# Weight sums T1 and T3 of the seven-product multiply moved from the vector engine to accumulating DMAs, with new slot rotation, load order, semaphores and GpSimd order

A Trainium2 kernel in raw Bass, reviewed for correctness before it was run.

## The reference

~~~python
import math
import jax, jax.numpy as jnp
from jax import lax
import numpy as np
D_MODEL = 2048
BATCH = 1
SEQ = 512
DEPTH = 1
CHUNK = 64
D_MIX = D_MODEL
SB_HEADS = 8
SB_HEAD_DIM = 128
D_SB = SB_HEADS * SB_HEAD_DIM
POOL_WINDOWS = (2, 4, 8, 16)
POOL_GROUPS = len(POOL_WINDOWS)
D_POOL = D_MIX - D_SB
POOL_GROUP = D_POOL // POOL_GROUPS
D_IN = 4 * D_SB + 2 * D_POOL
Q_BLOCK = 128
EPS = 1e-6
kernel_name = "hybrid_stickbreak_pool_block"
def _rmsnorm(x, gain):
    x32 = x.astype(jnp.float32)
    y = x32 * lax.rsqrt(jnp.mean(x32 * x32, axis=-1, keepdims=True) + EPS)
    return (y * gain.astype(jnp.float32)).astype(x.dtype)
def _stick_breaking(q, k, v):
    b, h, s, dh = q.shape
    nb = s // Q_BLOCK
    scale = 1.0 / math.sqrt(dh)
    k_pos = jnp.arange(s, dtype=jnp.int32)
    q_blocks = q.reshape(b, h, nb, Q_BLOCK, dh).transpose(2, 0, 1, 3, 4)
    starts = jnp.arange(nb, dtype=jnp.int32) * Q_BLOCK
    def block(args):
        q_blk, start = args
        q_pos = start + jnp.arange(Q_BLOCK, dtype=jnp.int32)
        z = jnp.einsum('bhqd,bhkd->bhqk', q_blk, k,
                       preferred_element_type=jnp.float32) * scale
        mask = k_pos[None, :] < q_pos[:, None]
        log_keep = jnp.where(mask, jax.nn.log_sigmoid(-z), 0.0)
        log_after = lax.cumsum(log_keep, axis=3, reverse=True) - log_keep
        a = jnp.where(mask, jnp.exp(jax.nn.log_sigmoid(z) + log_after), 0.0)
        return jnp.einsum('bhqk,bhkd->bhqd', a.astype(v.dtype), v)
    out = lax.map(block, (q_blocks, starts))
    return out.transpose(1, 2, 0, 3, 4).reshape(b, h, s, dh)
def _multiscale_pool(u, w_pool, pool_scale):
    b, s, _ = u.shape
    u32 = u.astype(jnp.float32)
    c = jnp.cumsum(u32, axis=1)
    t = jnp.arange(s, dtype=jnp.int32)
    outs = []
    for g, w in enumerate(POOL_WINDOWS):
        sl = slice(g * POOL_GROUP, (g + 1) * POOL_GROUP)
        cg = c[:, :, sl]
        lag = jnp.pad(cg[:, :s - w], ((0, 0), (w, 0), (0, 0)))
        count = jnp.minimum(t + 1, w).astype(jnp.float32)[None, :, None]
        mixed = (cg - lag) / count - u32[:, :, sl]
        outs.append(jnp.einsum('bsc,cd->bsd', mixed, w_pool[g].astype(jnp.float32)))
    y = jnp.concatenate(outs, axis=-1) * pool_scale.astype(jnp.float32)
    return y.astype(u.dtype)
def setup_inputs(seed: int = 0) -> dict:
    key = jax.random.key(seed)
    ks = jax.random.split(key, 8)
    x = jax.random.normal(ks[0], (BATCH, SEQ, D_MODEL), jnp.float32)
    pre_norm_gain = 1.0 + 0.05 * jax.random.normal(ks[1], (DEPTH, D_MODEL), jnp.float32)
    w_in = jax.random.normal(ks[2], (DEPTH, D_MODEL, D_IN), jnp.float32) * D_MODEL ** -0.5
    w_pool = jax.random.normal(ks[3], (DEPTH, POOL_GROUPS, POOL_GROUP, POOL_GROUP), jnp.float32) * POOL_GROUP ** -0.5
    pool_scale = 1.0 + 0.1 * jax.random.normal(ks[4], (DEPTH, D_POOL), jnp.float32)
    w_out = jax.random.normal(ks[5], (DEPTH, D_MIX, D_MODEL), jnp.float32) * D_MIX ** -0.5
    post_norm_gain = 1.0 + 0.05 * jax.random.normal(ks[6], (DEPTH, D_MODEL), jnp.float32)
    return {"x": x, "pre_norm_gain": pre_norm_gain, "w_in": w_in, "w_pool": w_pool,
            "pool_scale": pool_scale, "w_out": w_out, "post_norm_gain": post_norm_gain}
def reference(x, pre_norm_gain, w_in, w_pool, pool_scale, w_out, post_norm_gain):
    b, s, _ = x.shape
    split_at = [D_SB, 2 * D_SB, 3 * D_SB, 4 * D_SB, 4 * D_SB + D_POOL]
    h = x
    for layer in range(DEPTH):
        hn = _rmsnorm(h, pre_norm_gain[layer])
        proj = jnp.einsum('bsd,de->bse', hn, w_in[layer])
        q, k, v, g_a, u_b, g_b = jnp.split(proj, split_at, axis=-1)
        def heads(t):
            return t.reshape(b, s, SB_HEADS, SB_HEAD_DIM).transpose(0, 2, 1, 3)
        y_a = _stick_breaking(heads(q), heads(k), heads(v))
        y_a = y_a.transpose(0, 2, 1, 3).reshape(b, s, D_SB) * jax.nn.silu(g_a)
        y_b = _multiscale_pool(u_b, w_pool[layer], pool_scale[layer]) * jax.nn.silu(g_b)
        mix = jnp.concatenate([y_a, y_b], axis=-1)
        out = jnp.einsum('bse,ed->bsd', mix, w_out[layer])
        h = h + _rmsnorm(out, post_norm_gain[layer])
    return h
_drawn_inputs = setup_inputs
def setup_inputs(seed=0):
    import zlib
    import numpy as np
    out = dict(_drawn_inputs(seed))
    spreads = {}
    factors = {}
    for name, (base, spread) in spreads.items():
        noise = np.random.default_rng([zlib.crc32(name.encode()), seed]).standard_normal(out[name].shape)
        drawn = base * np.exp(spread * noise) if base else spread * noise
        out[name] = __import__('jax').numpy.asarray(drawn.astype(out[name].dtype))
    for name, factor in factors.items():
        out[name] = (out[name] * factor).astype(out[name].dtype)
    return out
~~~

## The kernel before

This version passed the check below.

Parts that the change does not touch are left out, as marked.

~~~python
from contextlib import ExitStack
import concourse.bass as bass
from concourse import mybir
F32 = mybir.dt.float32
F32R = mybir.dt.float32r
ACT = mybir.ActivationFunctionType
ALU = mybir.AluOpType
AX_X = mybir.AxisListType.X
P = 128
BANK = 512
SEQ = 512
D = 2048
KT = D // P
HEADS = 8
HD = 128
D_SB = HEADS * HD
GROUPS = 4
WINDOWS = (2, 4, 8, 16)
MAX_WINDOW = WINDOWS[-1]
TT = SEQ // P
CHUNK = 2048
KC = CHUNK // BANK
KK = KT // KC
PER_HEAD = 5
HEAD_CHUNKS = PER_HEAD * HEADS
OUT_CHUNKS = (D // BANK) * KK
SCALE = float(HD) ** -0.5
EPS = 1e-6
WIDTH = [SEQ - P * b for b in range(TT)]
START = [0, BANK, 2 * BANK, BANK + WIDTH[1]]
TRI_COLS = sum(WIDTH)
PRODUCTS = 7
A11, R1, S2, S4, S3, A12, A22 = range(PRODUCTS)
HALF = SEQ // 2
KH = KT // 2
OPERAND = KH * HALF
QUARTER = KH * P
UNITS = HEAD_CHUNKS // 2
UNIT_KINDS = PER_HEAD
LAST_UNIT = UNITS - 1
V_STEPS = KT
V_ORDER = [k + half for k in range(KH) for half in (0, KH)]
STEPS = V_STEPS + PRODUCTS * UNITS
RAW_SLOTS = 7
HI_SLOTS = 3
X_SLOTS = 4
ROLE = [[2, 6, 0, 4, 3, 5, 1]]
for _u in range(1, UNITS):
    _r = ROLE[-1]
    ROLE.append([_r[0], _r[4], _r[5], _r[2], _r[1], _r[3], _r[6]])
OUT_KK = (0, 2, 3, 1)
MIX_ORDER = (0, 1, 2, 3, 8, 9, 10, 11, 12, 13, 4, 5, 6, 14, 15, 7)
OUT_HALVES = 2 * OUT_CHUNKS
ROW_HALVES = 2 * TT
OUT_SLOTS = 4
def step_of(u, p):
    return V_STEPS + PRODUCTS * u + p
def half_slot(j):
    return ROLE[LAST_UNIT][j % RAW_SLOTS]
def slot_turns():
    landed = [0] * RAW_SLOTS
    turn = {}
    def lands(key, slot):
        landed[slot] += 1
        turn[key] = 16 * landed[slot]
    for i in range(1, V_STEPS):
        lands(("v", i), i % RAW_SLOTS)
    for u in range(UNITS):
        for p in (0, 4, 3, 5):
            lands((u, p), ROLE[u][p])
    for j in range(OUT_HALVES + ROW_HALVES):
        lands(("half", j), half_slot(j))
    return turn
TURN = slot_turns()
def hybrid_layer(nc, xT, x, pre_gain, w_v, w_heads, w_pool, pool_scale, w_out, post_gain, out):
    with ExitStack() as ctx:
        def sb(name, shape, dt=F32, scope=ctx):
            return scope.enter_context(nc.sbuf_tensor(name, shape, dt))
        def sem(name):
            return ctx.enter_context(nc.semaphore(name))
        rstd_dram = nc.dram_tensor("rstd_dram", (SEQ,), F32, kind="Internal").ap()
        with ExitStack() as early:
            fill = sb("fill", [P, P], scope=early)
        a_hi = sb("a_hi", [P, PRODUCTS * OPERAND], F32R)
        with ExitStack() as early:
            sb("x_rows_pad", [P, 3 * OPERAND], scope=early)
            x_rows = sb("x_rows", [P, TT * D], scope=early)
        a_lo = sb("a_lo", [P, PRODUCTS * OPERAND], F32R)
        mix = sb("mix", [P, KT * SEQ])
        with ExitStack() as heads:
            raw = sb("raw", [P, RAW_SLOTS * QUARTER], scope=heads)
        with ExitStack() as heads:
            raw_lo = sb("raw_lo", [P, RAW_SLOTS * QUARTER], F32R, heads)
            post_gain_rows = sb("post_gain_rows", [P, D], scope=heads)
        sb("raw_kept", [P, RAW_SLOTS * QUARTER])
        w_hi = sb("w_hi", [P, HI_SLOTS * QUARTER], F32R)
        neg_tri = sb("neg_tri", [P, P], F32R)
        neg_ones = sb("neg_ones", [P, P], F32R)
# ... lines 99 to 151 left out
        ps = ctx.enter_context(nc.psum_tensor("ps", [P, 8 * BANK], F32))
# ... lines 153 to 155 left out
        Y = 3
        ACC = 4
        POOL = 6
        V_BANK = ((ACC, ACC + 1, 2, 0), (1, Y, POOL, POOL + 1))
# ... lines 160 to 162 left out
        def rows_bank(dc, s):
            return bank((ACC if dc % 2 == 0 else 0) + s)
        gain_loaded = sem("gain_loaded")
        scale_loaded = sem("scale_loaded")
        rows_gain_loaded = sem("rows_gain_loaded")
        x_loaded = [sem(f"x_loaded{i}") for i in range(V_STEPS)]
        w0_loaded = [sem(f"w0_loaded{i}") for i in range(2)]
        raw_loaded = [sem(f"raw_loaded{i}") for i in range(RAW_SLOTS)]
        x_rows_loaded = [sem(f"x_rows_loaded{i}") for i in range(TT)]
        wp_loaded = sem("wp_loaded")
        out_stored = sem("out_stored")
        x_hi_done = sem("x_hi_done")
        x_split = sem("x_split")
        w0_hi_done = sem("w0_hi_done")
        w0_split = sem("w0_split")
        w_hi_done = sem("w_hi_done")
        w_split = sem("w_split")
        w_summed = sem("w_summed")
        step_done = sem("step_done")
        v_rows_done = sem("v_rows_done")
        v_drained = sem("v_drained")
        squared = sem("squared")
        ms_ready = sem("ms_ready")
        rstd_ready = sem("rstd_ready")
        rstd_sent = sem("rstd_sent")
        rstd_spread = sem("rstd_spread")
        rstd_col_loaded = sem("rstd_col_loaded")
        hn_done = sem("hn_done")
        a_summed = sem("a_summed")
        a_hi_done = sem("a_hi_done")
        a_split = sem("a_split")
        pool_const = sem("pool_const")
        vec_const = sem("vec_const")
        copied = sem("copied")
        combined = sem("combined")
        qk_hi_done = sem("qk_hi_done")
        qk_ready = sem("qk_ready")
# ... lines 200 to 202 left out
        z_ln = sem("z_ln")
        softplus_done = sem("softplus_done")
        softplus_masked = sem("softplus_masked")
        softplus_hi = sem("softplus_hi")
        softplus_ready = sem("softplus_ready")
# ... lines 208 to 211 left out
        logits_done = sem("logits_done")
        weights_exp = sem("weights_exp")
        weights_masked = sem("weights_masked")
        weights_hi = sem("weights_hi")
        weights_ready = sem("weights_ready")
# ... lines 217 to 244 left out
        POOL_CONSTS = 4
        FINAL_PIECES = 2
# ... lines 247 to 249 left out
        def mix_tile(k):
            return mix[:, k * SEQ:(k + 1) * SEQ]
        def raw_slot(t, slot):
            return t[:, slot * QUARTER:(slot + 1) * QUARTER]
        def hi_slot(g):
            return w_hi[:, g % HI_SLOTS * QUARTER:(g % HI_SLOTS + 1) * QUARTER]
        def step_slot(g):
            if g < V_STEPS:
                return g % RAW_SLOTS
            return ROLE[(g - V_STEPS) // PRODUCTS][(g - V_STEPS) % PRODUCTS]
        def out_weights(t, t3, slot):
            if slot == OUT_SLOTS - 1:
                return t3[:, :]
            return t[:, (4 + slot) * OPERAND:(5 + slot) * OPERAND]
        def unit_chunks(u):
            i, r = u // UNIT_KINDS, u % UNIT_KINDS
            h0, h1 = 2 * i, 2 * i + 1
# ... lines 267 to 272 left out
        def unit_tiles(u):
# ... lines 274 to 278 left out
            if r == 1:
                return mix_tile(HEADS + h0), mix_tile(HEADS + h1)
            return mix_tile(h), mix_tile(HEADS + h)
        def p0_copy(u):
            return work[:, 0:HALF] if u % UNIT_KINDS == 0 else unit_tiles(u)[0][:, 0:HALF]
        block = ctx.enter_context(nc.Block())
        @block.sync
        def _(sp):
# ... lines 287 to 296 left out
            def load_v(i):
                if i >= RAW_SLOTS:
                    sp.wait_ge(step_done, i - RAW_SLOTS + 1)
                slot = i % RAW_SLOTS
                sp.dma_start(raw_slot(raw, slot).rearrange("p (g c) -> p g c", g=2),
                             v_weights(i)).then_inc(raw_loaded[slot], 16)
            load_x(0)
            for g in range(2):
                sp.dma_start(raw[:, g * BANK:(g + 1) * BANK],
                             w_v[g * KK][:, 0:BANK]).then_inc(w0_loaded[g], 16)
            for i in (1, 2, 3):
                load_x(i)
                load_v(i)
                load_x_rows(i - 1)
            load_x_rows(3)
            for i in (4, 5, 6):
                load_x(i)
                load_v(i)
            sp.dma_start(pool_scale_col[:, :], pool_scale).then_inc(scale_loaded, 16)
            for i in range(7, V_STEPS):
                load_x(i)
                load_v(i)
            def load_b(u, p):
                n1, n2 = unit_chunks(u)
                n = n1 if p in (0, 5) else n2
                a = QUARTER if p in (3, 5) else 0
                slot = ROLE[u][p]
                sp.dma_start(raw_slot(raw, slot),
                             w_heads[n][:, a:a + QUARTER]).then_inc(raw_loaded[slot], 16)
            def load_wp(z):
                sp.dma_start(wp_raw[:, :], w_pool[z]).then_inc(wp_loaded, 16)
            for p, last in ((0, 9), (4, 10), (3, 11), (5, 12)):
                sp.wait_ge(step_done, last + 1)
                load_b(0, p)
            for u in range(LAST_UNIT):
                i, r = u // UNIT_KINDS, u % UNIT_KINDS
                if r == 3:
                    sp.wait_ge(y_done, 2 * i + 1)
                    load_wp(2 * i)
                for p, freed in ((0, 0), (4, 1), (3, 2), (5, 3)):
                    sp.wait_ge(step_done, step_of(u, freed) + 1)
                    if r == 3 and p == 5:
                        sp.wait_ge(pool_done, 2 * i + 1)
                        load_wp(2 * i + 1)
                    load_b(u + 1, p)
            def load_half(j):
                slot = half_slot(j)
                if j < OUT_HALVES:
                    src = w_out[KK * (j // 2 // KK) + OUT_KK[j // 2 % KK]]
                    b = j % 2
                else:
                    src, b = x[(j - OUT_HALVES) // 2], j % 2
                sp.dma_start(raw_slot(raw, slot),
                             src[:, b * QUARTER:(b + 1) * QUARTER]).then_inc(raw_loaded[slot], 16)
            for j in range(RAW_SLOTS):
                sp.wait_ge(step_done, step_of(LAST_UNIT, j) + 1)
                load_half(j)
            sp.dma_start(post_gain_rows[:, :],
                         post_gain.partition_broadcast(P)).then_inc(rows_gain_loaded, 16)
            for j in range(RAW_SLOTS, OUT_HALVES + RAW_SLOTS):
# ... lines 357 to 367 left out
        @block.scalar
        def _(act):
            act.dma_start(pre_gain_col[:, :], pre_gain).then_inc(gain_loaded, 16)
            act.preload_act_table_set("natural_log_exp_and_others")
            def x_hi_of(i):
                k = V_ORDER[i]
                act.wait_ge(x_loaded[i], 16)
                if i >= X_SLOTS:
                    act.wait_ge(step_done, i - X_SLOTS + 1)
                act.activation(x_hi[i % X_SLOTS][:, :], mix_tile(k), ACT.Copy,
                               scale=pre_gain_col[:, k:k + 1]).then_inc(x_hi_done, 1)
            def w_hi_of(g):
                u, p = (g - V_STEPS) // PRODUCTS, (g - V_STEPS) % PRODUCTS
                slot = step_slot(g)
                if g < V_STEPS:
                    act.wait_ge(raw_loaded[slot], TURN["v", g])
                elif p in (0, 3, 5):
                    act.wait_ge(raw_loaded[slot], TURN[u, p])
                else:
                    act.wait_ge(w_summed, 4 * u + (1, 2, 6, 4).index(p) + 1)
                if g >= HI_SLOTS:
                    act.wait_ge(step_done, g - HI_SLOTS + 1)
                act.activation(hi_slot(g), raw_slot(raw, slot), ACT.Copy).then_inc(w_hi_done, 1)
            def square_of(s):
                rows = x_rows[:, s * D:(s + 1) * D]
                act.wait_ge(x_rows_loaded[s], 16)
                act.activation(rows, rows, ACT.Square, accum_out=ss_col[:, s:s + 1]).then_inc(squared, 1)
            def pairs(t, q, half, tok):
                k = half * KH + 2 * q
                return t[:, k * SEQ:(k + 2) * SEQ].rearrange(
                    "p (k t) -> p k t", k=2)[:, :, tok * HALF:(tok + 1) * HALF]
            def operand(t, op, q):
                a = op * OPERAND + 2 * q * HALF
                return t[:, a:a + 2 * HALF]
            def split3(t):
                return t.rearrange("p (k t) -> p k t", k=2)
            def a_hi_of(q, op):
                dst = operand(a_hi, op, q)
                if op in (A11, A12, A22):
# ... lines 407 to 409 left out
                    return
                act.wait_ge(a_summed, 4 * q + (R1, S2, S3, S4).index(op) + 1)
                if op == S3:
                    act.activation(split3(dst), pairs(mix, q, 0, 1), ACT.Copy).then_inc(a_hi_done, 1)
# ... lines 414 to 416 left out
            def v_drain(g, s):
                if (s, g) == (TT - 1, 1):
                    act.wait_ge(step_done, V_STEPS)
                else:
                    act.wait_ge(v_rows_done, 2 * s + g + 1)
# ... lines 422 to 428 left out
            act.wait_ge(w0_loaded[0], 16)
            act.activation(w_hi[:, 0:BANK], raw[:, 0:BANK], ACT.Copy).then_inc(w0_hi_done, 1)
            act.wait_ge(w0_loaded[1], 16)
            act.activation(w_hi[:, BANK:2 * BANK], raw[:, BANK:2 * BANK], ACT.Copy).then_inc(w_hi_done, 1)
            for i in (1, 2, 3):
                x_hi_of(i)
# ... lines 435 to 468 left out
            def copy_out(u, p):
                act.wait_ge(step_done, step_of(u, p) + 1)
                src = product_bank(step_of(u, p))
                if p == 0:
                    if u % UNIT_KINDS in (2, 4):
                        act.wait_ge(v_ready, u // UNIT_KINDS * 2 + u % UNIT_KINDS // 2)
                    act.activation(p0_copy(u), src, ACT.Copy).then_inc(copied, 1)
                elif p == 1:
# ... lines 477 to 498 left out
            def softplus_hi_of(h):
                act.wait_ge(softplus_masked, 2 * h + 2)
                if h % 2 == 1:
                    act.wait_ge(pool_done, h + 1)
                act.activation(tri_hi[:, :], tri[:, :], ACT.Copy).then_inc(softplus_hi, 1)
            def weights_exp_of(h):
                act.wait_ge(logits_done, h + 1)
                act.activation(tri[:, :], scores, ACT.Exp).then_inc(weights_exp, 1)
            def weights_hi_of(h):
                act.wait_ge(weights_masked, 2 * h + 2)
                act.activation(tri_hi[:, :], tri[:, :], ACT.Copy).then_inc(weights_hi, 1)
            def v_hi_of(h):
# ... lines 511 to 539 left out
            def mix_hi_of(k):
                act.wait_ge(step_done, step_of(LAST_UNIT, k // 4) + 1)
                if k < HEADS:
                    act.wait_ge(y_free, k + 1)
                else:
                    act.wait_ge(pool_free, k - HEADS + 1)
                act.activation(a_hi[:, k * SEQ:(k + 1) * SEQ], mix_tile(k), ACT.Copy).then_inc(mix_hi_done, 1)
            def o_hi_of(n):
                if n < OUT_SLOTS - 1:
                    act.wait_ge(step_done, step_of(LAST_UNIT, 4 + n) + 1)
                elif n == OUT_SLOTS - 1:
                    act.wait_ge(y_done, HEADS)
                else:
                    act.wait_ge(o_chunk_done, n - OUT_SLOTS + 1)
                for b in range(2):
                    j = 2 * n + b
                    act.wait_ge(raw_loaded[half_slot(j)], TURN["half", j])
                    act.activation(out_weights(a_hi, o_hi3, n % OUT_SLOTS)[:, b * QUARTER:(b + 1) * QUARTER],
                                   raw_slot(raw, half_slot(j)), ACT.Copy).then_inc(o_hi_done, 1)
            for u in range(UNITS):
                i, r = u // UNIT_KINDS, u % UNIT_KINDS
# ... lines 561 to 658 left out
            def rows_square(s, dc):
                n = TT * dc + s
                if dc == 3:
                    act.wait_ge(rows_done, 3 * 3 + s + 1)
                elif s == TT - 1:
                    act.wait_ge(o_chunk_done, KK * (dc + 1))
                else:
# ... lines 666 to 670 left out
            for n in range(2, OUT_CHUNKS - KK):
                if n + 2 < OUT_CHUNKS - 1 and n > 1:
                    if n + 2 >= OUT_SLOTS:
                        o_hi_of(n + 2)
# ... lines 675 to 681 left out
                rows_square(s, TT - 1)
        @block.vector
        def _(dve):
            dve.memset(neg_half[:, :], -0.5).then_inc(vec_const, 1)
            dve.memset(ones_col[:, :], 1.0).then_inc(vec_const, 1)
            VEC = 2
            def x_lo_of(i):
                k = V_ORDER[i]
                dve.wait_ge(x_hi_done, i + 1)
                dve.scalar_tensor_tensor(x_lo[i % X_SLOTS][:, :], mix_tile(k), pre_gain_col[:, k:k + 1],
                                         x_hi[i % X_SLOTS][:, :].bitcast(F32),
                                         ALU.mult, ALU.subtract).then_inc(x_split, 1)
            def w_lo_of(g):
                dve.wait_ge(w_hi_done, g + 1)
                slot = step_slot(g)
                dve.tensor_tensor(raw_slot(raw_lo, slot), raw_slot(raw, slot), hi_slot(g).bitcast(F32),
                                  ALU.subtract).then_inc(w_split, 1)
            def w_sum(u, p):
                def landed(at):
                    dve.wait_ge(raw_loaded[ROLE[u][at]], TURN[u, at])
                if p == 1:
                    dve.wait_ge(step_done, step_of(u - 1, 4) + 1 if u else 14)
                    landed(0)
                    landed(4)
                    a, b, count = 0, 4, 1
                elif p == 2:
                    dve.wait_ge(step_done, step_of(u - 1, 5) + 1 if u else 15)
                    landed(3)
                    dve.wait_ge(w_summed, 4 * u + 1)
                    a, b = 1, 3
                elif p == 6:
                    dve.wait_ge(step_done, step_of(u - 1, 6) + 1 if u else 16)
                    landed(5)
                    dve.wait_ge(w_summed, 4 * u + 2)
                    a, b = 2, 5
                else:
                    a, b = 4, 3
                dve.tensor_tensor(raw_slot(raw, ROLE[u][p]), raw_slot(raw, ROLE[u][a]),
                                  raw_slot(raw, ROLE[u][b]), ALU.add).then_inc(w_summed, 1)
            def pairs(t, q, half, tok):
                k = half * KH + 2 * q
                return t[:, k * SEQ:(k + 2) * SEQ].rearrange(
                    "p (k t) -> p k t", k=2)[:, :, tok * HALF:(tok + 1) * HALF]
            def operand(t, op, q):
                a = op * OPERAND + 2 * q * HALF
                return t[:, a:a + 2 * HALF]
            def split3(t):
                return t.rearrange("p (k t) -> p k t", k=2)
            def hn_of(q):
                if q == 0:
                    dve.wait_ge(rstd_spread, 16)
                for k in (2 * q, 2 * q + 1, KH + 2 * q, KH + 2 * q + 1):
                    dve.scalar_tensor_tensor(mix_tile(k), mix_tile(k), pre_gain_col[:, k:k + 1],
                                             rstd_rows[:, :], ALU.mult, ALU.mult).then_inc(hn_done, 1)
                dve.wait_ge(hn_done, 4 * (q + 1))
# ... lines 737 to 765 left out
            dve.wait_ge(w0_hi_done, 1)
            dve.tensor_tensor(raw_lo[:, 0:BANK], raw[:, 0:BANK], w_hi[:, 0:BANK].bitcast(F32),
                              ALU.subtract).then_inc(w0_split, 1)
            dve.wait_ge(w_hi_done, 1)
            dve.tensor_tensor(raw_lo[:, BANK:2 * BANK], raw[:, BANK:2 * BANK],
                              w_hi[:, BANK:2 * BANK].bitcast(F32), ALU.subtract).then_inc(w_split, 1)
            for i in (1, 2, 3):
                x_lo_of(i)
                w_lo_of(i)
                if i == 2:
                    dve.wait_ge(pool_const, 1)
                    dve.reciprocal(positions[:, :], positions[:, :]).then_inc(vec_const, 1)
                    dve.wait_ge(vec_const, VEC + 1)
                    for g, w in enumerate(WINDOWS):
                        dve.tensor_scalar(count_fix[:, g * MAX_WINDOW:(g + 1) * MAX_WINDOW],
                                          positions[:, :], float(w), 1.0, ALU.mult,
                                          ALU.max).then_inc(vec_const, 1)
            dve.wait_ge(squared, TT)
            dve.tensor_scalar(ms_col[:, :], ss_col[:, :], 1.0 / D, EPS, ALU.mult,
                              ALU.add).then_inc(ms_ready, 1)
            x_lo_of(4)
            w_lo_of(4)
            for i in range(2, V_STEPS):
                if i + 3 < V_STEPS:
                    x_lo_of(i + 3)
                if i >= V_STEPS - 2:
                    w_sum(0, i - V_STEPS + 3)
                if i > 2:
                    w_lo_of(i + 2)
                q, part = (i - 4) // 3, (i - 4) % 3
                if i >= 4:
                    if part == 0:
                        hn_of(q)
                        a_lo_of(q, A11)
                    if part == 1:
                        a_sums(q)
                        a_lo_of(q, R1)
                        a_lo_of(q, S2)
                    if part == 2:
                        a_sum4(q)
                        a_lo_of(q, S4)
                        if i < V_STEPS - 1:
                            for op in (S3, A12, A22):
                                a_lo_of(q, op)
            def combine(u, p):
                n1, n2 = unit_tiles(u)
                dve.wait_ge(step_done, step_of(u, p) + 1)
                src = product_bank(step_of(u, p))
                if p == 3:
                    dve.wait_ge(copied, 4 * u + 3)
                    if u % UNIT_KINDS == 0 and u:
                        dve.wait_ge(y_done, u // UNIT_KINDS * 2)
                    if u % UNIT_KINDS in (2, 4):
                        dve.wait_ge(u_mixed, u // UNIT_KINDS * 2 + u % UNIT_KINDS // 2)
                    dve.tensor_tensor(n2[:, 0:HALF], p2_neg[:, :], src, ALU.subtract).then_inc(combined, 1)
                elif p == 4:
                    dve.tensor_tensor(n2[:, HALF:SEQ], p1_neg[:, :], src,
                                      ALU.subtract).then_inc(combined, 1)
                else:
                    dve.tensor_tensor(n1[:, 0:HALF], p0_copy(u), src, ALU.add).then_inc(combined, 1)
            def k_lo_of(h):
                dve.wait_ge(qk_hi_done, 2 * h + 1)
# ... lines 828 to 833 left out
            def softplus_of(h):
                dve.wait_ge(z_ln, h + 1)
                dve.scalar_tensor_tensor(tri[:, :], scores, 0.0, tri[:, :],
                                         ALU.max, ALU.add).then_inc(softplus_done, 1)
            def softplus_lo_of(h):
                dve.wait_ge(softplus_hi, h + 1)
# ... lines 840 to 862 left out
            def u_window_of(z):
# ... lines 864 to 871 left out
                dve.tensor_tensor_scan(cumsum[:, MAX_WINDOW:], ones_col[:, 0:1].to_broadcast([P, SEQ]),
                                       src, 0.0, ALU.mult, ALU.add).then_inc(u_summed, 1)
                lagged = MAX_WINDOW - WINDOWS[z // 2]
                dve.wait_ge(u_summed, z + 1)
                dve.tensor_tensor(work[:, :], cumsum[:, MAX_WINDOW:], cumsum[:, lagged:lagged + SEQ],
                                  ALU.subtract).then_inc(u_window, 1)
            def u_mixed_of(z):
# ... lines 879 to 883 left out
                dve.wait_ge(u_fixed, z + 1)
                dve.scalar_tensor_tensor(work[:, :], work[:, :], 1.0 / WINDOWS[i], mix_tile(HEADS + z),
                                         ALU.mult, ALU.subtract).then_inc(u_mixed, 1)
            def mixed_lo_of(z):
# ... lines 888 to 894 left out
            def pool_of(i, t):
                rows = mix_tile(HEADS + 2 * i + t)
                if i == 0 and t == 0:
                    dve.wait_ge(scale_loaded, 16)
                dve.wait_ge(pool_done, 2 * i + 2)
# ... lines 900 to 902 left out
            def mix_lo_of(k):
                dve.wait_ge(mix_hi_done, MIX_ORDER.index(k) + 1)
                dve.tensor_tensor(a_lo[:, k * SEQ:(k + 1) * SEQ], mix_tile(k),
                                  a_hi[:, k * SEQ:(k + 1) * SEQ].bitcast(F32),
                                  ALU.subtract).then_inc(mix_split, 1)
            def o_lo_of(n):
                for b in range(2):
                    j = 2 * n + b
                    cols = slice(b * QUARTER, (b + 1) * QUARTER)
                    dve.wait_ge(o_hi_done, j + 1)
                    dve.tensor_tensor(out_weights(a_lo, o_lo3, n % OUT_SLOTS)[:, cols],
                                      raw_slot(raw, half_slot(j)),
                                      out_weights(a_hi, o_hi3, n % OUT_SLOTS)[:, cols].bitcast(F32),
                                      ALU.subtract).then_inc(o_split, 1)
            for u in range(UNITS):
                i, r = u // UNIT_KINDS, u % UNIT_KINDS
                h0, h1 = 2 * i, 2 * i + 1
                last = u == LAST_UNIT
                for p in range(PRODUCTS):
                    if p in (4, 5, 6):
                        combine(u, p - 1)
                    if p == 0:
                        w_sum(u, 6)
                    if p == 1:
                        w_sum(u, 4)
                    if p in (5, 6) and not last:
                        w_sum(u + 1, p - 4)
                    if u == 0 and p < 3:
                        a_lo_of(3, (S3, A12, A22)[p])
                    if u == 0 and p == 1:
                        dve.memset(cumsum[:, 0:MAX_WINDOW], 0.0).then_inc(vec_const, 1)
                    if r == 0:
                        if i > 0:
                            if p == 0:
                                gate_logsig_of(h0 - 1, 0)
                            if p == 2:
                                gate_of(h0 - 1, 0)
                            if p == 3:
                                weights_lo_of(h0 - 1)
                            if p == 4:
                                gate_logsig_of(h0 - 1, 1)
                                pool_of(i - 1, 0)
                    if r == 1:
                        if p == 0:
                            k_lo_of(h0)
                            q_lo_of(h0)
                        if p == 2 and i > 0:
                            gate_of(h0 - 1, 1)
                            y_of(h0 - 1)
# ... lines 952 to 1038 left out
            for s in range(TT):
                dve.tensor_reduce(out_ms[:, s:s + 1], out_ss[:, 4 * s:4 * s + 3], AX_X,
                                  ALU.add).then_inc(out_summed, 1)
                dve.wait_ge(out_summed, 2 * s + 1)
                dve.tensor_scalar(out_ms[:, s:s + 1], out_ms[:, s:s + 1], D * EPS, None,
                                  ALU.add).then_inc(out_summed, 1)
                dve.wait_ge(out_summed, 2 * s + 2)
                dve.wait_ge(rows_squared, 12 + s + 1)
                dve.tensor_scalar(out_ms[:, s:s + 1], out_ss[:, 4 * s + 3:4 * s + 4],
                                  out_ms[:, s:s + 1], 1.0 / D, ALU.add,
                                  ALU.mult).then_inc(out_ms_ready, 1)
                rows_gain(s, 3)
                dve.wait_ge(rows_free, TT * 3 + s + 1)
                dve.wait_ge(out_rstd_ready, s + 1)
                for a, b in final_pieces(s):
                    j = OUT_HALVES + 2 * s + a // QUARTER
                    dve.wait_ge(raw_loaded[half_slot(j)], TURN["half", j])
                    rows = mix[:, s * D + a:s * D + b]
                    c = half_slot(j) * QUARTER + a % QUARTER
                    dve.scalar_tensor_tensor(rows, rows, out_rstd[:, s:s + 1], raw[:, c:c + b - a],
                                             ALU.mult, ALU.add).then_inc(final_done, 1)
        @block.gpsimd
        def _(pool):
            pool.iota(positions[:, :], [[1, MAX_WINDOW]], base=1, channel_multiplier=0,
                      allow_small_or_imprecise_dtypes=True).then_inc(pool_const, 1)
            pool.memset(fill[:, :], -1.0).then_inc(pool_const, 1)
            pool.wait_ge(pool_const, 2)
            pool.tensor_copy(neg_ones[:, :], fill[:, :]).then_inc(pool_const, 1)
            pool.affine_select(out=neg_tri[:, :], in_=fill[:, :], compare_op=ALU.is_ge, fill=0.0, base=0,
                               pattern=[[-1, P]], channel_multiplier=1).then_inc(pool_const, 1)
            pool.wait_ge(ms_ready, 1)
            pool.wait_ge(vec_const, 1)
            pool.tensor_tensor(rstd_by_four[:, :], ms_col[:, :], neg_half[:, 0:1].to_broadcast([P, TT]),
                               ALU.pow).then_inc(rstd_ready, 1)
            def mask(done):
                for first, step in ((START[0], START[1] - START[0]), (START[3], START[2] - START[3])):
                    sq = tri[:, first:first + 2 * step].rearrange("p (b c) -> p b c", b=2)[:, :, 0:P]
                    pool.affine_select(out=sq, in_=sq, compare_op=ALU.is_gt, fill=0.0, base=0,
                                       pattern=[[0, 2], [1, P]], channel_multiplier=-1).then_inc(done, 1)
            for h in range(HEADS):
                pool.wait_ge(softplus_done, h + 1)
                mask(softplus_masked)
                pool.wait_ge(weights_exp, h + 1)
                mask(weights_masked)
            for s in range(TT):
                pool.wait_ge(out_ms_ready, s + 1)
                pool.tensor_tensor(out_rstd[:, s:s + 1], out_ms[:, s:s + 1], neg_half[:, 0:1],
                                   ALU.pow).then_inc(out_rstd_ready, 1)
        @block.tensor
        def _(pe):
            def three(dst, sta, mov, first, last):
                pe.matmul(dst, sta[0], mov[0], start=first, stop=False, skip_group_check=True)
                pe.matmul(dst, sta[0], mov[1], start=False, stop=False, skip_group_check=True)
                return pe.matmul(dst, sta[1], mov[0], start=False, stop=last, skip_group_check=True)
            def both(pair, a, b):
                return pair[0][:, a:b], pair[1][:, a:b]
            def values_step(i):
                slot = i % RAW_SLOTS
                hi, lo = hi_slot(i), raw_slot(raw_lo, slot)
                xh, xl = x_hi[i % X_SLOTS], x_lo[i % X_SLOTS]
                if i == 0:
                    for g in range(2):
# ... lines 1101 to 1107 left out
                    for g in range(2):
                        pe.wait_ge(*((w0_split, 1) if g == 0 else (w_split, 1)))
                        for s in range(TT):
# ... lines 1111 to 1113 left out
                            mm = pe.matmul(bank(V_BANK[g][s]), xl[:, s * P:(s + 1) * P], hi[:, cols],
                                           start=False, stop=False, skip_group_check=True)
                    mm.then_inc(step_done, 1)
                    return
                pe.wait_ge(x_split, i + 1)
                pe.wait_ge(w_split, i + 1)
                for s in range(TT):
                    for g in range(2):
                        mm = three(bank(V_BANK[g][s]), both((xh, xl), s * P, (s + 1) * P),
                                   both((hi, lo), g * BANK, (g + 1) * BANK), False, i == V_STEPS - 1)
                        if i == V_STEPS - 1 and (s, g) != (TT - 1, 1):
                            mm.then_inc(v_rows_done, 1)
                mm.then_inc(step_done, 1)
            for i in range(V_STEPS):
                values_step(i)
            def product(u, p):
# ... lines 1130 to 1145 left out
                for k in range(KH):
                    a = p * OPERAND + k * HALF
                    mm = three(dst, both((hi, lo), k * P, (k + 1) * P), both((a_hi, a_lo), a, a + HALF),
                               k == 0 and p in (0, 1, 5), k == KH - 1)
                mm.then_inc(step_done, 1)
            def tri_part(b, skip=0):
                return START[b] + skip * P, START[b] + WIDTH[b]
# ... lines 1153 to 1232 left out
            mix_needed(0)
            pe.wait_ge(combined, 3 * UNITS)
            rows_tile(0, 0, 0)
            suffix_sums(HEADS - 1)
            pe.wait_ge(copied, 4 * UNITS)
            rows_tile(0, 1, 0)
            pe.wait_ge(o_split, 4)
# ... lines 1240 to 1248 left out
            for n in range(2, OUT_CHUNKS - KK):
# ... lines 1250 to 1253 left out
                for s in range(TT):
                    if c == 0 and dc == 1 and s == Y:
                        pe.wait_ge(y_free, HEADS)
                    if c == 0 and dc == 2:
                        pe.wait_ge(rows_free, s + 1)
# ... lines 1259 to 1269 left out
def kernel(x, pre_norm_gain, w_in, w_pool, pool_scale, w_out, post_norm_gain):
# ... lines 1271 to 1295 left out
    args = {name: nc.dram_tensor(name, a.shape, F32, kind="ExternalInput").ap()
            for name, a in arrays.items()}
    out = nc.dram_tensor("out", (TT, P, D), F32, kind="ExternalOutput").ap()
# ... lines 1299 to 1302 left out
~~~

## The change

The change takes two of the four weight sums per unit off VectorE. For T1, SyncE loads the first chunk's quarter into its slot, and a GpSimd DMA with `accum_op=ALU.add` adds the second chunk's quarter. T3 is formed the same way in slot role 4, so VectorE computes only T2 and T4. `ROLE`, the load order, `TURN` and the GpSimd loop are rearranged so that each load goes into the slot freed by the next finished product.

~~~diff
--- before.py
+++ after.py
@@ -43,12 +43,12 @@
 STEPS = V_STEPS + PRODUCTS * UNITS
 RAW_SLOTS = 7
 HI_SLOTS = 3
 X_SLOTS = 4
-ROLE = [[2, 6, 0, 4, 3, 5, 1]]
+ROLE = [[3, 2, 0, 5, 4, 6, 1]]
 for _u in range(1, UNITS):
     _r = ROLE[-1]
-    ROLE.append([_r[0], _r[4], _r[5], _r[2], _r[1], _r[3], _r[6]])
+    ROLE.append([_r[1], _r[0], _r[5], _r[3], _r[2], _r[4], _r[6]])
 OUT_KK = (0, 2, 3, 1)
 MIX_ORDER = (0, 1, 2, 3, 8, 9, 10, 11, 12, 13, 4, 5, 6, 14, 15, 7)
 OUT_HALVES = 2 * OUT_CHUNKS
 ROW_HALVES = 2 * TT
@@ -65,9 +65,9 @@
         turn[key] = 16 * landed[slot]
     for i in range(1, V_STEPS):
         lands(("v", i), i % RAW_SLOTS)
     for u in range(UNITS):
-        for p in (0, 4, 3, 5):
+        for p in (1, 0, 4, 3, 5):
             lands((u, p), ROLE[u][p])
     for j in range(OUT_HALVES + ROW_HALVES):
         lands(("half", j), half_slot(j))
     return turn
@@ -177,8 +177,10 @@
         w0_split = sem("w0_split")
         w_hi_done = sem("w_hi_done")
         w_split = sem("w_split")
         w_summed = sem("w_summed")
+        t1_summed = sem("t1_summed")
+        t3_summed = sem("t3_summed")
         step_done = sem("step_done")
         v_rows_done = sem("v_rows_done")
         v_drained = sem("v_drained")
         squared = sem("squared")
@@ -317,26 +319,26 @@
                 load_x(i)
                 load_v(i)
             def load_b(u, p):
                 n1, n2 = unit_chunks(u)
-                n = n1 if p in (0, 5) else n2
+                n = n1 if p in (0, 1, 5) else n2
                 a = QUARTER if p in (3, 5) else 0
                 slot = ROLE[u][p]
                 sp.dma_start(raw_slot(raw, slot),
                              w_heads[n][:, a:a + QUARTER]).then_inc(raw_loaded[slot], 16)
             def load_wp(z):
                 sp.dma_start(wp_raw[:, :], w_pool[z]).then_inc(wp_loaded, 16)
-            for p, last in ((0, 9), (4, 10), (3, 11), (5, 12)):
+            for p, last in ((1, 9), (0, 10), (4, 11), (3, 12), (5, 13)):
                 sp.wait_ge(step_done, last + 1)
                 load_b(0, p)
             for u in range(LAST_UNIT):
                 i, r = u // UNIT_KINDS, u % UNIT_KINDS
                 if r == 3:
                     sp.wait_ge(y_done, 2 * i + 1)
                     load_wp(2 * i)
-                for p, freed in ((0, 0), (4, 1), (3, 2), (5, 3)):
+                for p, freed in ((1, 0), (0, 1), (4, 2), (3, 3), (5, 4)):
                     sp.wait_ge(step_done, step_of(u, freed) + 1)
-                    if r == 3 and p == 5:
+                    if r == 3 and p == 3:
                         sp.wait_ge(pool_done, 2 * i + 1)
                         load_wp(2 * i + 1)
                     load_b(u + 1, p)
             def load_half(j):
@@ -382,10 +384,14 @@
                 if g < V_STEPS:
                     act.wait_ge(raw_loaded[slot], TURN["v", g])
                 elif p in (0, 3, 5):
                     act.wait_ge(raw_loaded[slot], TURN[u, p])
+                elif p == 1:
+                    act.wait_ge(t1_summed, 16 * (u + 1))
+                elif p == 4:
+                    act.wait_ge(t3_summed, 16 * (u + 1))
                 else:
-                    act.wait_ge(w_summed, 4 * u + (1, 2, 6, 4).index(p) + 1)
+                    act.wait_ge(w_summed, 2 * u + (2, 6).index(p) + 1)
                 if g >= HI_SLOTS:
                     act.wait_ge(step_done, g - HI_SLOTS + 1)
                 act.activation(hi_slot(g), raw_slot(raw, slot), ACT.Copy).then_inc(w_hi_done, 1)
             def square_of(s):
@@ -696,27 +702,18 @@
                 slot = step_slot(g)
                 dve.tensor_tensor(raw_slot(raw_lo, slot), raw_slot(raw, slot), hi_slot(g).bitcast(F32),
                                   ALU.subtract).then_inc(w_split, 1)
             def w_sum(u, p):
-                def landed(at):
-                    dve.wait_ge(raw_loaded[ROLE[u][at]], TURN[u, at])
-                if p == 1:
-                    dve.wait_ge(step_done, step_of(u - 1, 4) + 1 if u else 14)
-                    landed(0)
-                    landed(4)
-                    a, b, count = 0, 4, 1
-                elif p == 2:
+                if p == 2:
                     dve.wait_ge(step_done, step_of(u - 1, 5) + 1 if u else 15)
-                    landed(3)
-                    dve.wait_ge(w_summed, 4 * u + 1)
+                    dve.wait_ge(raw_loaded[ROLE[u][3]], TURN[u, 3])
+                    dve.wait_ge(t1_summed, 16 * (u + 1))
                     a, b = 1, 3
-                elif p == 6:
+                else:
                     dve.wait_ge(step_done, step_of(u - 1, 6) + 1 if u else 16)
-                    landed(5)
-                    dve.wait_ge(w_summed, 4 * u + 2)
+                    dve.wait_ge(raw_loaded[ROLE[u][5]], TURN[u, 5])
+                    dve.wait_ge(w_summed, 2 * u + 1)
                     a, b = 2, 5
-                else:
-                    a, b = 4, 3
                 dve.tensor_tensor(raw_slot(raw, ROLE[u][p]), raw_slot(raw, ROLE[u][a]),
                                   raw_slot(raw, ROLE[u][b]), ALU.add).then_inc(w_summed, 1)
             def pairs(t, q, half, tok):
                 k = half * KH + 2 * q
@@ -787,10 +784,10 @@
             w_lo_of(4)
             for i in range(2, V_STEPS):
                 if i + 3 < V_STEPS:
                     x_lo_of(i + 3)
-                if i >= V_STEPS - 2:
-                    w_sum(0, i - V_STEPS + 3)
+                if i == V_STEPS - 1:
+                    w_sum(0, 2)
                 if i > 2:
                     w_lo_of(i + 2)
                 q, part = (i - 4) // 3, (i - 4) % 3
                 if i >= 4:
@@ -922,12 +919,10 @@
                     if p in (4, 5, 6):
                         combine(u, p - 1)
                     if p == 0:
                         w_sum(u, 6)
-                    if p == 1:
-                        w_sum(u, 4)
-                    if p in (5, 6) and not last:
-                        w_sum(u + 1, p - 4)
+                    if p == 6 and not last:
+                        w_sum(u + 1, 2)
                     if u == 0 and p < 3:
                         a_lo_of(3, (S3, A12, A22)[p])
                     if u == 0 and p == 1:
                         dve.memset(cumsum[:, 0:MAX_WINDOW], 0.0).then_inc(vec_const, 1)
@@ -1074,13 +1069,32 @@
                 for first, step in ((START[0], START[1] - START[0]), (START[3], START[2] - START[3])):
                     sq = tri[:, first:first + 2 * step].rearrange("p (b c) -> p b c", b=2)[:, :, 0:P]
                     pool.affine_select(out=sq, in_=sq, compare_op=ALU.is_gt, fill=0.0, base=0,
                                        pattern=[[0, 2], [1, P]], channel_multiplier=-1).then_inc(done, 1)
-            for h in range(HEADS):
-                pool.wait_ge(softplus_done, h + 1)
-                mask(softplus_masked)
-                pool.wait_ge(weights_exp, h + 1)
-                mask(weights_masked)
+            def add_b(u, p, done):
+                slot = ROLE[u][p]
+                a = 0 if p == 1 else QUARTER
+                pool.wait_ge(raw_loaded[slot], TURN[u, p])
+                pool.dma_start(raw_slot(raw, slot), w_heads[unit_chunks(u)[1]][:, a:a + QUARTER],
+                               accum_op=ALU.add).then_inc(done, 16)
+            add_b(0, 1, t1_summed)
+            add_b(0, 4, t3_summed)
+            for u in range(UNITS):
+                i, r = u // UNIT_KINDS, u % UNIT_KINDS
+                h0 = 2 * i
+                if r in (0, 2) and u:
+                    h = h0 - 1 if r == 0 else h0
+                    pool.wait_ge(weights_exp, h + 1)
+                    mask(weights_masked)
+                if u < LAST_UNIT:
+                    add_b(u + 1, 1, t1_summed)
+                if r in (1, 4):
+                    pool.wait_ge(softplus_done, h0 + 1 if r == 1 else h0 + 2)
+                    mask(softplus_masked)
+                if u < LAST_UNIT:
+                    add_b(u + 1, 4, t3_summed)
+            pool.wait_ge(weights_exp, HEADS)
+            mask(weights_masked)
             for s in range(TT):
                 pool.wait_ge(out_ms_ready, s + 1)
                 pool.tensor_tensor(out_rstd[:, s:s + 1], out_ms[:, s:s + 1], neg_half[:, 0:1],
                                    ALU.pow).then_inc(out_rstd_ready, 1)
~~~

## The check

The check is the build for the chip, then a run in the instruction-level simulator with its race detector on. The run must end, and the outputs must be finite and agree with the reference within bounds. The ways it can end:

A. it passes
B. a data race: two accesses to the same memory (SBUF, PSUM or DRAM) that nothing orders, a PSUM bank conflict among them
C. a semaphore race: a wait that different increments can meet, or an increment or clear that is not ordered with a wait and can change what the wait sees
D. deadlock or hang: instructions wait on each other for ever, whether the build finds the cycle, the simulator stops, or the run times out
E. NaN or inf turns up in an output or on the way
F. wrong values: finite, but they differ from the reference by more than the check allows
G. a read of memory that was never written or still holds another tile's data, or an access out of bounds
H. the build refuses the kernel: no space, an operand or instruction that the hardware rules do not allow, or a check of the builder such as low-precision accumulation
I. the chip stops the program with an error

## The review, before the run

**Slots.** `ROLE[0] = [3, 2, 0, 5, 4, 6, 1]`. The last value steps in those slots are 10, 9, 14, 12, 11, 13 and 15. The first loads wait for steps 9, 10, 11, 12 and 13, and the sums wait for `step_done` 15 and 16. All match. Later units put roles 1, 0, 4, 3, 5 into old roles 0, 1, 2, 3, 4, and the waits `(1, 0), (0, 1), (4, 2), (3, 3), (5, 4)` agree. Role 2 takes old role 5 and role 6 stays. Both sums wait for those steps. Safe.

**In-place low parts.** `raw` and `raw_lo` appear to share an address, because one scope closes before the other opens. A sum must therefore read its inputs before `w_lo_of` overwrites them. From the prologue, `w_lo_of` runs two steps ahead. `w_sum(u+1, 2)` at p 6 then precedes the low part of role 1, and `w_sum(u, 6)` at p 0 precedes that of role 2. Safe.

**Values.** T1 is n1 first quarter plus n2 first quarter. T3 is n2 first plus n2 second. T2 and T4 add roles 3 and 5. These are the same sums as before. Everything is fp32 without a cast, and accumulation is issued from GpSimd, as the Trainium skill's DMA page requires.

**Counts.** `w_summed` gets two increments per unit, and waits are `2*u+1` and `2*u+2`. `TURN` has five landings per unit in five distinct slots. The accumulating DMAs use their own semaphores. `raw_loaded` never has two loads in flight on one slot. The masks keep their order: 8 softplus and 8 weights calls.

**Accumulate against load.** `pool.wait_ge(raw_loaded[slot], TURN[u, p])` orders the add after the base load. Readers wait for `t1_summed` or `t3_summed`. Reuse of the slot follows the product that consumed the sum. Safe.

**Deadlock.** For r == 3, `load_wp(2*i+1)` now stands before `load_b(u+1, 3)`, which VectorE needs for `w_sum(u+1, 2)` at p 6. This hangs only if the first pool product needs VectorE work placed after that point. The other waits suggest it comes earlier, but those lines are not shown. The mask waits on GpSimd come before adds needed only later.

**Least trusted: `t1_summed` and `t3_summed`.** Each is one counter for all twenty units, fed by +16 from successive DMAs. `wait_ge(t1_summed, 16 * (u + 1))` is sound only if `add_b(u+1, 1)` cannot be in flight before `add_b(u, 1)` has landed.

- GpSimd issues `add_b(u+1, 1)` after `raw_loaded` for that slot. SyncE issues that load after `step_of(u, 0) + 1`.
- Product (u, 0) uses role 0, which needs no T1. Its low part is made at p 5 of unit u-1, before `w_sum(u, 2)` waits on T1 at p 6. T1 of u is first needed by product (u, 1).
- The PSUM bank seems to alternate by step. Product (u, 0) would then wait for `combine(u-1, 5)`, which also precedes the T1 wait on VectorE.
- Take u = 1. `add_b(2, 1)` needs only product (1, 0), and no mask wait stands before it. Nothing says `add_b(1, 1)` is complete, so the wait for 32 can be met partly by increments of the DMA for unit 2.
- T3 is the same. `add_b(u+1, 4)` needs product (u, 2), while T3 of u is consumed by product (u, 4). For r == 3 no mask wait intervenes.

Issuing both DMAs from GpSimd does not order their completions. The skill's DMA page asks for one semaphore per in-flight slot. The rest of the kernel's loads do this: sixteen `x_loaded`, seven `raw_loaded`, two `w0_loaded`. Timing probably keeps the DMAs apart in a run, so values would be right. A detector that goes by ordering should still object to these waits.

Chances: A 31%, B 6%, C 48%, D 7%, E 1%, F 2%, G 1%, H 3%, I 1%.

Forecast: C.

## The result

The version failed with a semaphore race.

~~~text
SemaphoreRace: Pool (I-3021) increments semaphore 142:t3_summed from 16 to 32 and is not ordered after Activation (I-617)'s wait for it >= 16, which can be met by Pool (I-3017) (incremented it to 16) and also by this update: on hardware the wait may pass after either.
~~~

## The repair

A later version passed the same check. Against the failing version:

~~~diff
--- before.py
+++ after.py
@@ -1068,18 +1068,20 @@
             def mask(done):
                 for first, step in ((START[0], START[1] - START[0]), (START[3], START[2] - START[3])):
                     sq = tri[:, first:first + 2 * step].rearrange("p (b c) -> p b c", b=2)[:, :, 0:P]
                     pool.affine_select(out=sq, in_=sq, compare_op=ALU.is_gt, fill=0.0, base=0,
                                        pattern=[[0, 2], [1, P]], channel_multiplier=-1).then_inc(done, 1)
             def add_b(u, p, done):
                 slot = ROLE[u][p]
                 a = 0 if p == 1 else QUARTER
                 pool.wait_ge(raw_loaded[slot], TURN[u, p])
+                if u:
+                    pool.wait_ge(w_hi_done, step_of(u - 1, p) + 1)
                 pool.dma_start(raw_slot(raw, slot), w_heads[unit_chunks(u)[1]][:, a:a + QUARTER],
                                accum_op=ALU.add).then_inc(done, 16)
             add_b(0, 1, t1_summed)
             add_b(0, 4, t3_summed)
             for u in range(UNITS):
                 i, r = u // UNIT_KINDS, u % UNIT_KINDS
                 h0 = 2 * i
                 if r in (0, 2) and u:
                     h = h0 - 1 if r == 0 else h0
~~~

## Why

**The fault.** All twenty T3 adds share one counter. `add_b` issues each as a DMA ending in `.then_inc(done, 16)`, with `t3_summed` passed in. ScalarE waits for unit u's sum with `act.wait_ge(t3_summed, 16 * (u + 1))`. That wait proves unit u's add has landed only if unit u+1's add cannot start counting first. Nothing in the shown code ensures this.

**The two sides in the message.** The only Activation waits on `t3_summed` are in `w_hi_of` for p == 4, and a threshold of 16 means u = 0. `step_of(0, 4)` is 16 + 4 = 20, so this is `w_hi_of(20)`. The first +16 comes from `add_b(0, 4, t3_summed)`. The step from 16 to 32 comes from `add_b(1, 4, t3_summed)`, issued at trip u = 0 of the Pool loop.

**What holds the second add back.**
- On GpSimd, trip u = 0 has no mask wait: `if r in (0, 2) and u:` is false for u = 0, and r = 0 is not in `(1, 4)`. The only waits in that trip before the DMA are the two `pool.wait_ge(raw_loaded[slot], TURN[u, p])`, first for `add_b(1, 1)` and then for this add.
- `ROLE[1]` is `[2, 3, 6, 5, 0, 4, 1]`, so role 4 of unit 1 is slot 0. That slot takes v loads 7 and 14 and then this load, so the threshold is 48.
- SyncE issues that load under `(4, 2)`, once `step_done` reaches `step_of(0, 2) + 1` = 19.
- Step 18 is product (0, 2). Its weights are role 2, the sum T2 of roles 1 and 3. It uses T1 but not T3.

So step 18 can finish while ScalarE has still not passed its T3 wait for step 20. The load, the Pool wait and the second add may then all go ahead. Both adds come from GpSimd, but issue order does not order their completions. This is the unordered pair the tool reports.

**The repair.** It adds two lines to `add_b`: `if u:` and `pool.wait_ge(w_hi_done, step_of(u - 1, p) + 1)`. `w_hi_done` is g + 1 once `w_hi_of(g)` is complete; `dve.wait_ge(w_hi_done, g + 1)` relies on the same count. For `add_b(1, 4)` the threshold is 21, which means that `w_hi_of(20)` has finished and its earlier T3 wait has passed.

**Cure or silence.** It is a cure. Before add u is issued, ScalarE has passed its wait for 16·u. Only adds 0 to u-1 had been issued by then, so that count requires every one of them to be complete. By induction at most one add is in flight per counter, and a full count means landed data. The same argument covers `t1_summed` and its second reader, `dve.wait_ge(t1_summed, 16 * (u + 1))` in `w_sum`. The repair touches nothing else: slots, load order and `TURN` stay as they were.

**Not settled.** The message names T3 only. The shared `t1_summed` lacks an ordering in the shown lines as well. Whether it would have been reported is open, since waits in the omitted lines may order some pairs. The message does not say that the failing run computed a wrong value. The cost of the extra wait was not measured.

## On a chip

It could do harm. The Trainium skill's page "DMA: Bandwidth & Descriptors" says that all 16 engines of a GpSimd DMA post their +1 separately, and that two DMAs in flight on one semaphore can satisfy a wait before the first has landed, with stale partitions seen on trn2. Here ScalarE would take the high part of a T3 slot still missing the second addend in some partitions; by the code, unit 0's add would have to stay unfinished until unit 1's had begun counting, several steps later, so for that pair the failure looks unlikely; other pairs were not worked out, and nothing in the shown code would report it (not run on a chip).

## The review in hindsight

The forecast was right. The deciding step was to ask what proves the previous add complete before the next is issued: "`add_b(u+1, 4)` needs product (u, 2), while T3 of u is consumed by product (u, 4)." The contrast with the one-semaphore-per-slot style of `raw_loaded` and `x_loaded` supported it.

One flaw is real. The review worked its example on T1 with u = 1, and for T3 it named only r == 3 as a trip with no mask wait. The reported pair lies at trip u = 0. There the guard `if r in (0, 2) and u:` also skips the mask, and r = 0 is not in `(1, 4)`, so nothing but `raw_loaded` stands before `add_b(1, 4, t3_summed)`. Evaluating the guard at the first trip would have given the exact pair, increment 16 to 32 against the wait for 16.

## What to carry to other kernels

When work moves from an in-order compute engine to DMAs that share a counting semaphore, each wait for 16·(u+1) needs proof that DMA u is complete before DMA u+1 is issued. Issue from one queue is not that proof, and neither, by itself, is a load wait that leads back to an earlier product which never used the summed data. Trace the issue condition back to its root, evaluating loop guards at the first trip too, and check that it passes through a consumer that waited for the previous DMA's full count. If it does not, gate the issue on that consumer, as this repair did, or use one semaphore per DMA in flight, as the skill's DMA page advises, and make the same check wherever such a semaphore is used again.
